# A change to a kernel

A Trainium2 kernel in raw Bass. Each change is traced through the code before it is run; then its result is given, and at the end why.

## The inputs

From the reference program:

~~~python
D_MODEL = 1024
BATCH = 1
SEQ = 512
DEPTH = 2
DEC_BATCH = 8
DEC_SEQ = 1
PAST_LEN = 2048
PAGE_SIZE = 128
N_A_LAYERS = DEPTH // 2
N_B_LAYERS = DEPTH - N_A_LAYERS
SSM_GROUP = 16
SSM_GROUPS = D_MODEL // SSM_GROUP
SSM_STATE = 64
DT_MIN = 0.001
DT_MAX = 0.1
N_HEADS = 16
QK_NOPE = 64
QK_ROPE = 32
V_HEAD = 64
Q_LORA = 512
KV_LORA = 256
ROPE_THETA = 10000.0
Q_BLOCK = 128
SM_SCALE = 1.0 / math.sqrt(QK_NOPE + QK_ROPE)
NEG_INF = -1e30
PEER_HEADS = 8
N_KEYS = 128
N_EXPERTS = N_KEYS * N_KEYS
PEER_D_KEY = 256
PEER_TOPK = 16
PEER_TOKEN_BLOCK = 128
EPS = 1e-6
kernel_name = "yoco_s5_mla_peer_adaln_step"
~~~

The reference program's inputs, by name, type and shape:

~~~text
x_prompt: float32 [1, 512, 1024]
x_sample: float32 [8, 1, 1024]
state_ssm_re: float32 [1, 8, 64, 64]
state_ssm_im: float32 [1, 8, 64, 64]
cache_kv_latent: float32 [160, 128, 256]
cache_k_rope: float32 [160, 128, 32]
page_table: int32 [8, 16]
c_prompt: float32 [1, 1024]
c_sample: float32 [8, 1024]
w_mod: float32 [2, 1024, 6144]
b_mod: float32 [2, 6144]
g_norm: float32 [2, 2, 1024]
ssm_a_re: float32 [1, 64, 64]
ssm_a_im: float32 [1, 64, 64]
ssm_log_dt: float32 [1, 64]
ssm_b_re: float32 [1, 64, 64, 16]
ssm_b_im: float32 [1, 64, 64, 16]
ssm_c_re: float32 [1, 64, 16, 64]
ssm_c_im: float32 [1, 64, 16, 64]
ssm_d: float32 [1, 1024]
ssm_w_glu: float32 [1, 1024, 2048]
w_mod_kv: float32 [1024, 2048]
b_mod_kv: float32 [2048]
g_kv_norm: float32 [1024]
w_dkv: float32 [1024, 256]
g_ckv: float32 [256]
w_kr: float32 [1024, 32]
w_ukv: float32 [256, 16, 128]
w_dq: float32 [1, 1024, 512]
g_cq: float32 [1, 512]
w_uq: float32 [1, 512, 1536]
w_o: float32 [1, 1024, 1024]
peer_w_q: float32 [2, 1024, 2048]
peer_keys: float32 [2, 8, 2, 128, 128]
peer_u: float32 [2, 16384, 1024]
peer_v: float32 [2, 16384, 1024]
w_mod_final: float32 [1024, 2048]
b_mod_final: float32 [2048]
g_final: float32 [1024]
~~~

## The kernel

This version passes the check below. Parts that the changes do not touch are left out, as marked.

~~~python
from contextlib import ExitStack
import numpy as np
import concourse.bass as bass
from concourse import mybir
F32 = mybir.dt.float32
I32 = mybir.dt.int32
U32 = mybir.dt.uint32
ALU = mybir.AluOpType
ACT = mybir.ActivationFunctionType
AX = mybir.AxisListType
P = 128
D = 1024
KD = D // P
SEQ = 512
NTILE = SEQ // P
NB = 8
NC9 = 1 + NB
EPS = 1e-6
G = 64
GP = 16
N = 64
TC = 8
CH = SEQ // TC
UC = CH + 2 * NB
RG = 16
PH = 8
N_KEYS = 128
TOPK = 16
HQ = PH * 2 * P
N_EXP = N_KEYS * N_KEYS
RING = 6
# ... lines 32 to 38 left out
KVL = 256
PAST = 2048
SM_SCALE = QKD ** -0.5
NR = G // RG
MB = 512
NMB = 32
# ... lines 45 to 47 left out
def program(nc, a):
    with ExitStack() as ctx:
        sem_names = {}
        def sem(name):
            sem_names[name] = ctx.enter_context(nc.semaphore(name))
            return sem_names[name]
        ARENA = 53200
        arena = ctx.enter_context(nc.sbuf_tensor("arena", [P, ARENA], F32))
        psum = ctx.enter_context(nc.psum_tensor("psum", [P, 8, 512], F32))
        def at(off, n, p0=0, p1=P):
            assert off + n <= ARENA, (off, n)
            return arena[p0:p1, off:off + n]
        def scratch(name, shape):
            return nc.dram_tensor(name, shape, F32, kind="Internal").ap()
        mod_dram = scratch("mod_rows", (NC9, NMB * MB))
        hs_dram = scratch("s5_sample_in", (NB, D))
        x1_dram = scratch("x_after_mixer", (SEQ, D))
        x1s_dram = scratch("xs_after_mixer", (NB, D))
# ... lines 66 to 70 left out
        IDENT = o; o += P
# ... lines 72 to 77 left out
        MODB = o; o += 2 * MB
# ... lines 79 to 84 left out
        CL = o; o += G * (TC + 1) * GP
        TOEP = o; o += G * P
        BL = o; o += G * P
        MINB = o; o += 2 * RG * P
        U2 = o; o += G * UC
        HX = o; o += G * (CH + NB)
        SJ = o; o += CH * 2 * (G // 2) + NB * 2 * (G // 2)
        H5 = o; o += (TC // 2) * D
        MA = o; o += D
        MS = o; o += D
# ... lines 95 to 105 left out
        ident = at(IDENT, P)
# ... lines 107 to 117 left out
        ksb = [at(KSB + i * RG * P, RG * P, 0, GP).rearrange("p (g m) -> p g m", g=RG) for i in range(2)]
        sj = at(SJ, CH * G).rearrange("p (c k g) -> p c k g", c=CH, k=2)
        si = at(SJ + CH * G, NB * G).rearrange("p (k g b) -> p k g b", k=2, g=G // 2)
# ... lines 121 to 127 stand in the diff
        b_re, b_im, c_re, c_im = (par[:, 3 * G + i * D:3 * G + (i + 1) * D].rearrange("p (g q) -> p g q", g=G)
                                  for i in range(4))
        t9 = (TC + 1) * G
# ... lines 131 to 162 left out
        s_x5 = sem("chunk_rows_loaded")
# ... lines 164 to 167 left out
        s_rld = [sem(f"rows_loaded{i}") for i in range(2)]
# ... lines 169 to 174 left out
        s_mm = sem("s5_round_products")
# ... lines 176 to 181 left out
        s_hx = sem("states_placed")
        s_gelu = sem("gelu_ready")
        s_wglu = sem("glu_weights_loaded")
        s_lw = sem("late_weights_loaded")
        s_zt = sem("glu_transposes")
        s_zc = sem("glu_transposes_copied")
        s_gm = sem("glu_products")
# ... lines 189 to 206 stand in the diff
        WHO = {"u": "A", "k": "A", "m": "A", "i": "V", "y": "V"}
        round_no = {key: n for n, key in enumerate(ROUNDS)}
        copied = {}
        for who in "AV":
            mine = [key for key in ROUNDS if WHO[key[0]] == who]
            for n, key in enumerate(mine):
                copied[key] = (who, n + 1)
        def wait_copied(eng, key):
            who, n = copied[key]
            eng.wait_ge(s_evA if who == "A" else s_evV, n)
        def half(n):
            return psum[:, 4 * (n % 2):4 * (n % 2) + 4, :]
        def pairs(eng, first, last, pair):
# ... lines 220 to 222 left out
            with eng.Fori(first // 2 + (first == 0), last // 2) as i:
                for b in range(2):
# ... lines 225 to 235 stand in the diff
        WQ = o; o += KD * HQ
        KEYS = o; o += 2 * PH * P
        RINGP = o; o += RING * 2 * D
        XT = o; o += 2 * D
        HT = o; o += 2 * D
        HTR = o; o += D
        PTMP = HTR
        QT = o; o += 2 * 4 * P
        PMOD = o; o += 6 * D
        SSB = o; o += 2 * PH * P
# ... lines 246 to 258 left out
        assert IDXP + 2 * P <= R32_END
        FMOD = o; o += 2 * D
# ... lines 261 to 266 stand in the diff
            q = 32 * (2 * (t % 2) + c)
            return psum[q:q + 32, i, :]
        def sums_read(t):
            return sum(8 if k % 5 < 4 else 1 for k in range(t + 1))
        wq = at(WQ, KD * HQ).rearrange("p (m k n) -> p m k n", m=4, k=KD)
# ... lines 272 to 274 left out
        htr = at(HTR, D).rearrange("p (k t) -> p k t", k=KD)
        ssb = at(SSB, 2 * PH * P).rearrange("p (h n) -> p h n", h=2 * PH)
        diag = at(DIAG, RING * 32).rearrange("p (r n) -> p r n", r=RING)
        iota16, sel8, eye32 = at(IOTA, TOPK), at(SEL, NB), at(EYE, 32)
        idx_dram = nc.dram_tensor("sample_idx", (NB, P), I32, kind="Internal").ap()
        gw_dram = scratch("sample_gates", (NB, P))
# ... lines 281 to 287 stand in the diff
        s_pq = sem("query_products")
        s_pqc = sem("queries_copied")
        s_ps = sem("key_scores")
        s_psc = sem("key_scores_copied")
# ... lines 292 to 294 left out
        s_g = sem("gates_ready")
# ... lines 296 to 308 left out
        def heads_of(t):
            return PH if t % 5 < 4 else PH // 4
        def slots_of(t):
            return P if t % 5 < 4 else SGRP
        def slot_no(t, m):
            layer, b = divmod(t, 5)
            return layer * (NTILE * P + SGRP) + b * P + m
        def peer_plan(layer):
            t0 = 5 * layer
            plan = []
            def prep(t, extra, m0):
# ... lines 320 to 330 left out
                for m in range(4):
                    for q in range(4):
                        extra[m0 + 11 + 5 * m + q].append(("query", t, m, q))
                    extra[m0 + 16 + 5 * m].append(("queried", t, m))
                    extra[m0 + 18 + 5 * m].append(("score", t, m))
# ... lines 336 to 342 stand in the diff
            for b in range(5):
# ... lines 344 to 357 stand in the diff
                    extra[5].append(("added", t - 1))
                    if layer:
# ... lines 360 to 370 stand in the diff
                    extra[at_].append(("shift", t + 1, 0, heads))
                    extra[at_ + 1].append(("exps", t + 1, 0, heads))
                    extra[at_ + 2].append(("gates", t + 1, 0, heads))
# ... lines 374 to 379 left out
        PLAN = [peer_plan(layer) for layer in range(2)]
        NORMS = ([("s5", 0)] + [("peer0", step[1]) for step in PLAN[0] if step[0] == "squares"]
                 + [("attention", j) for j in range(5)]
# ... lines 383 to 390 stand in the diff
        WDQ = o; o += KD * QL
        WUQ = o; o += (QL // P) * NH * QKD
# ... lines 393 to 396 left out
        SUB = o; o += 1 + NB
# ... lines 398 to 412 left out
        MH = o; o += 2 * D
# ... lines 414 to 431 left out
        CKR = [MHT + D, CK[1] + ROWK, CK[2] + ROWK]
# ... lines 433 to 539 left out
        def _(sp):
# ... lines 541 to 555 left out
            x5v = a["x_prompt"].rearrange("(c s j) d -> s c (j d)", s=2, j=TC // 2)
# ... lines 557 to 581 left out
            for r in range(NR):
                wait_copied(sp, ("k", r))
                for s in range(TC):
                    sp.dma_start(toep[GP * s:GP * (s + 1), RG * r:RG * (r + 1), GP * s:P],
                                 ksb[r % 2][:, :, 0:P - GP * s]).then_inc(s_toep[r], 16)
            wait_copied(sp, ("i", NR - 1))
            for r in range(NR):
                sp.wait_ge(s_toep[r], 16 * TC)
            mod_loads(MOD_ONE, NMB, MOD_PLACES[1])
# ... lines 591 to 621 stand in the diff
                             ).then_inc(s_pmod, 16)
                sp.dma_start(at(PMOD + 3 * D, 3 * D, 0, NB), mod_dram[1:NC9, c0:c0 + 3 * D]).then_inc(s_pmod, 16)
                sp.dma_start(at(PTMP, D), a["g_norm"][2 * layer + 1:2 * layer + 2, :].partition_broadcast(P)
                             ).then_inc(s_pmod, 16)
            def final_loads():
                sp.dma_start(at(FMOD, 2 * D), mod_dram[0:1, 14 * D:16 * D].partition_broadcast(P)
                             ).then_inc(s_mm1, 16)
                sp.dma_start(at(FG, D), a["g_final"].partition_broadcast(P)).then_inc(s_mm1, 16)
# ... lines 630 to 636 stand in the diff
                stage = f"peer{layer}"
                def load(t):
                    b = t % 5
                    if t % 5 >= 2:
                        sp.wait_ge(s_xn, out_no(t - 2))
                    src = x_in[P * b:P * (b + 1)] if b < 4 else xs_in
                    sp.dma_start(at(XT + (t % 2) * D, D, 0, rows_of(t)), src).then_inc(s_rld[t % 2], 16)
                def store(t):
                    b = t % 5
                    sp.wait_ge(s_xn, out_no(t) + layer)
                    dst = x_out[P * b:P * (b + 1)] if b < 4 else xs_out
# ... lines 648 to 661 stand in the diff
                for b in range(5):
                    t = t0 + b
                    if b == 3 and layer:
                        sp.wait_ge(s_ph, t + 1)
                        sp.dma_start(at(FMODS, 2 * D, 0, NB), mod_dram[1:NC9, 14 * D:16 * D]).then_inc(s_mm1, 16)
                    if b == 3 and meanwhile:
                        meanwhile()
                    if b == 3:
                        ts_ = t0 + 4
                        sp.wait_ge(s_ph, ts_ + 1)
                        sp.dma_start(ph_dram, at(HT + (ts_ % 2) * D, D, 0, NB)).then_inc(s_shs, 16)
# ... lines 673 to 713 left out
            def attention_sync():
# ... lines 715 to 765 left out
                for i in range(2):
                    sp.wait_ge(s_rst[i], row_no(STORES, "residual", 4 - i))
                    sp.wait_ge(s_kvs[i], 32 * (3 - i))
            def attention_store(j):
# ... lines 770 to 776 stand in the diff
            peer_tiles(1, x3_dram, x3s_dram, a["out_y_p"], a["out_y_s"])
        @block.gpsimd
        def _(pool):
            n = [0]
            def link(ins):
                n[0] += 1
                ins.then_inc(pool_step, 1)
                pool.wait_ge(pool_step, n[0])
# ... lines 785 to 803 left out
            pool.memset(u2[:, :, CH:UC], 0.0).then_inc(s_tz, 1)
            def gather(t, m, ix):
                n_ = slot_no(t, m)
# ... lines 807 to 812 stand in the diff
                for t in range(5 * layer, 5 * layer + 4):
                    idx = at(IDXP + (t % 2) * P, P).bitcast(I32)
                    for m in range(P):
                        if m % TOPK == 0:
                            pool.wait_ge(s_idx, 8 * t + m // TOPK + 1)
                        gather(t, m, idx[:, m:m + 1])
                ixs = at(IXS, SGRP).bitcast(I32)
                pool.wait_ge(s_sld, 16 * (layer + 1))
                for m in range(SGRP):
                    gather(5 * layer + 4, m, ixs[:, m:m + 1])
            def attention_pool():
# ... lines 824 to 827 left out
                rows = at(SUB + 1, NB).bitcast(I32)
# ... lines 829 to 850 left out
        def _(act):
            n = [0]
            def link(ins):
                n[0] += 1
                ins.then_inc(act_step, 1)
                act.wait_ge(act_step, n[0])
# ... lines 857 to 887 left out
            for key in [k for k in ROUNDS if WHO[k[0]] == "A"]:
# ... lines 889 to 900 left out
                elif kind == "k":
                    if r >= 2:
                        act.wait_ge(s_toep[r - 2], 16 * TC)
                    ins = act.activation(ksb[r % 2].rearrange("p (b g) m -> p b (g m)", b=4), ps[0:GP], ACT.Copy)
                else:
                    if r >= 2:
                        act.wait_ge(s_mm, round_no[("i", r - 2)] + 1)
                    ins = act.activation(minb[r % 2].rearrange("p (b g) m -> p b (g m)", b=4), ps, ACT.Copy)
                ins.then_inc(s_evA, 1)
            mod_evac(MOD_ONE, NMB)
            act.wait_ge(s_scd, 1)
# ... lines 912 to 940 stand in the diff
                R = rows_of(t)
                act.wait_ge(s_ms, norm_no(f"peer{t // 5}", t % 5))
                act.activation(stat[0:R, 2 + t % 2:3 + t % 2], stat[0:R, 2 + t % 2:3 + t % 2], ACT.Sqrt
                               ).then_inc(s_rt, 1)
            def peer_turned(t):
                R = rows_of(t)
                act.wait_ge(s_pt, t + 1)
                if t >= 7:
                    act.wait_ge(s_rst[t % 2], row_no(STORES, "peer1", t - 7))
                act.activation(htr[:, :, 0:R], psum[:, 4:6, :].rearrange("p b (k t) -> p (b k) t", k=4)[:, :, 0:R],
                               ACT.Copy).then_inc(s_ptc, 1)
# ... lines 952 to 973 left out
            def sample_scored(t):
                act.wait_ge(s_ps, 4 * t + 4)
                act.wait_ge(s_idx, 8 * (t - 1) + 2)
                act.activation(ssb[:, 0:4, :].rearrange("p h n -> p (h n)"), psum[:, 6, :], ACT.Copy
                               ).then_inc(s_psc, 4)
            def peer_exps(t, h0, h1):
                R = P
                bv = at(BV + h0 * TOPK, (h1 - h0) * TOPK, 0, R)
                act.wait_ge(s_bv, exp_no(t, h0))
                act.activation(bv, bv, ACT.Exp).then_inc(s_ex, 1)
            def expert_weight(t, m):
# ... lines 985 to 987 left out
                act.wait_ge(s_dots, n_ + 1)
# ... lines 989 to 997 stand in the diff
                    if m == 0:
                        act.wait_ge(s_gs, 16 * (t // 5 + 1))
                    gate_ = at(GS + m, 1)
                act.activation(wcol, col, ACT.Copy, scale=gate_).then_inc(s_gl, 1)
                act.wait_ge(s_gl, 2 * n_ + 2)
                if t % 5 < 4:
                    act.activation(diag[:, n_ % RING, :], eye32, ACT.Copy, scale=wcol).then_inc(s_dg, 1)
                else:
                    act.activation(diag[:, n_ % RING, 0:NB], sel8, ACT.Copy, scale=wcol).then_inc(s_dg, 1)
# ... lines 1007 to 1015 left out
            def peer_act(layer):
                for what, *which in PLAN[layer]:
# ... lines 1018 to 1035 left out
                    elif what == "slot":
                        expert_weight(*which)
                    elif what == "fsquares":
# ... lines 1039 to 1044 stand in the diff
                act.wait_ge(s_rld[j % 2], row_no(LOADS, "attention", j))
                act.wait_ge(s_mmr, 1)
# ... lines 1047 to 1151 left out
        def _(dve):
            n = [0]
            def link(ins):
                n[0] += 1
                ins.then_inc(vec, 1)
                dve.wait_ge(vec, n[0])
            def tt(out, x, y, op):
                link(dve.tensor_tensor(out, x, y, op))
# ... lines 1160 to 1249 left out
            for gp in range(2):
                rows = slice(64 * gp, 64 * gp + 64)
# ... lines 1252 to 1283 left out
            for r in range(NR):
# ... lines 1285 to 1287 left out
                for k in range(2):
                    for gp in range(2):
                        src = ps[64 * k:64 * k + 64, :, gp:4:2, :]
                        rows = slice(64 * gp, 64 * gp + 64)
# ... lines 1292 to 1338 left out
            for gp in range(2):
                dve.tensor_copy(hxv[64:P, gp], hpv[64 * gp:64 * gp + 64, 1]).then_inc(s_hx, 1)
            for r in range(NR):
                no = round_no[("y", r)]
                dve.wait_ge(s_mm, no + 1)
                ps = half(no).rearrange("p b (g t q) -> p (b g) t q", g=4, t=TC)
                for s in range(2):
                    yv = h5[64 * s:64 * s + 64, RG * r:RG * (r + 1)]
# ... lines 1347 to 1367 stand in the diff
                dve.wait_ge(s_sq, norm_no(f"peer{t // 5}", t % 5))
                dve.tensor_scalar(st, stat[0:R, t % 2:t % 2 + 1], 1.0 / D, EPS, ALU.mult, ALU.add
                                  ).then_inc(s_ms, 1)
            def peer_norm(t):
                R = rows_of(t)
                st = stat[0:R, 2 + t % 2:3 + t % 2]
                x, h = at(XT + (t % 2) * D, D, 0, R), at(HT + (t % 2) * D, D, 0, R)
                sc = at(PMOD + (D if R == P else 4 * D), D, 0, R)
# ... lines 1376 to 1381 stand in the diff
                R = rows_of(t)
                h, sh = at(HT + (t % 2) * D, D, 0, R), at(PMOD + (0 if R == P else 3 * D), D, 0, R)
                dve.tensor_tensor(h, h, sh, ALU.add).then_inc(s_ph, 1)
                dve.wait_ge(s_ph, t + 1)
            def best16(chains, half):
                steps = (lambda x, v, i: dve.max(v[:, 0:8], x), lambda x, v, i: dve.max_index(i[:, 0:8], v[:, 0:8], x),
# ... lines 1388 to 1490 left out
            def final_norm(t):
# ... lines 1492 to 1497 left out
                if j == 4:
                    dve.wait_ge(s_mm1, 96 + 48)
                    sc = at(mods + D, D, 0, R)
# ... lines 1501 to 1503 left out
                dve.wait_ge(s_pq, 4 * min(t + 2, 10))
                if j:
                    dve.wait_ge(s_rst[(t - 1) % 2], row_no(STORES, "peer1", j - 1))
                link(dve.reciprocal(st, st))
                stt(y, x, st, at(mods + D, D, 0, R), ALU.mult, ALU.mult)
            def final_shifted(t):
                j, R = t - 5, rows_of(t)
# ... lines 1511 to 1528 stand in the diff
                    elif what == "norm":
                        peer_norm(*which)
                    elif what == "shifted":
# ... lines 1532 to 1538 left out
                    elif what == "slot":
                        expert_dot(*which)
                    elif what == "out":
# ... lines 1542 to 1547 stand in the diff
                        final_norm(*which)
                    elif what == "shifted_out":
                        final_shifted(*which)
# ... lines 1551 to 1743 left out
            def attention_out(j):
                R = rows5(j)
                x = at(MX + (j % 2) * D, D, 0, R)
                ga = at(MH + (0 if j < 4 else D), D, 0, R)
# ... lines 1748 to 1757 left out
        def _(pe):
# ... lines 1759 to 1781 left out
            for no, (kind, r) in enumerate(ROUNDS):
# ... lines 1783 to 1803 left out
                for gl in range(RG):
                    g = RG * r + gl
                    bank, slot = gl // 4, gl % 4
# ... lines 1807 to 1819 left out
                    else:
                        out = ps[0:CH + NB, bank, P * slot:P * (slot + 1)]
# ... lines 1822 to 1850 stand in the diff
                if half_ == 0:
                    pe.wait_ge(s_ph, t + 1)
                    if t:
                        pe.wait_ge(s_pqc, 4 * t)
# ... lines 1855 to 1859 left out
            def peer_query(t, m, q):
                R = rows_of(t)
                if q == 0:
                    if m < 2:
# ... lines 1864 to 1876 stand in the diff
            def peer_score(t, m):
                R = rows_of(t)
                n_ = 4 * t + m
                pe.wait_ge(s_pqc, n_ + 1)
                if n_ >= 2:
                    pe.wait_ge(s_psc, n_ - 1)
# ... lines 1883 to 1908 left out
            def expert_value(t, m):
# ... lines 1910 to 1914 left out
                if t % 5 < 4:
                    for c in range(2):
                        for i in range(4):
                            rows = slice(32 * i, 32 * i + 32)
# ... lines 1919 to 1928 left out
                    pe.sem_inc(s_yp, 1)
            def peer_pe(layer):
# ... lines 1931 to 1936 stand in the diff
                        peer_score(*which)
                    elif what == "squery":
                        sample_query(*which)
# ... lines 1940 to 2250 left out
~~~

## The check

Each version is built for the chip and then run in the instruction-level simulator with its race detector on. The run must end, and the outputs must be finite and agree with the reference within bounds. A version can fail by a data race, a semaphore race, a deadlock, NaN or inf, wrong values, a read of memory that it has not written, or a refusal by the build. The simulator fills memory that was never written with NaN and refuses most reads of bytes that still belong to an earlier tile.

## Change 1, to the kernel above

~~~diff
--- before.py
+++ after.py
@@ -121,7 +121,8 @@
         hpx = at(HPX, (CH + 1) * 3 * (G // 2)).rearrange("p (c m) -> p c m", c=CH + 1)
         h5 = at(H5, (TC // 2) * D).rearrange("p (g j q) -> p g j q", g=G, j=TC // 2)
         x5 = at(U2, (TC // 2) * D).rearrange("p (j d) -> p j d", j=TC // 2)
-        z5 = at(SJ, (TC // 2) * D).rearrange("p (j d) -> p j d", j=TC // 2)
+        Z5 = BL + D
+        z5 = at(Z5, (TC // 2) * D).rearrange("p (j d) -> p j d", j=TC // 2)
         mod_a, mod_s = at(MA, D), at(MS, D)
         par = at(PARAM, NPAR)
         a_re, a_im, log_dt = par[:, 0:G], par[:, G:2 * G], par[:, 2 * G:3 * G]
@@ -189,18 +190,20 @@
         s_sg = sem("glu_gate_ready")
         s_ga = sem("glu_block_ready")
         s_x1 = sem("mixer_out_ready")
+        s_x1r = sem("mixer_inputs_loaded")
         s_out = sem("outputs_stored")
         def norm_no(stage, j):
             return NORMS.index((stage, j)) + 1
-        LATE_GLU, LATE_Q, LATE_HEADS = 16, (48, 128), 96
+        LATE_GLU, LATE_Q, LATE_HEADS = 16, (64, 144), 112
         LOADS = ("peer0", "attention", "residual", "peer1")
         STORES = ("peer0", "residual", "peer1")
         def row_slot(stage, j):
             return (j + (stage == "peer1")) % 2
         def row_no(passes, stage, j):
             slot = row_slot(stage, j)
-            before = sum(row_slot(q, m) == slot for q in passes[:passes.index(stage)] for m in range(5))
-            return 16 * (before + sum(row_slot(stage, m) == slot for m in range(j + 1)))
+            mine = [(q, m) for q in passes[:passes.index(stage) + 1] for m in range(5 if q != stage else j + 1)
+                    if row_slot(q, m) == slot and not (passes is LOADS and q == "peer0" and m < 2)]
+            return 16 * len(mine)
         ROUNDS = ([("u", r) for r in range(NR)] + [("k", r) for r in range(NR)]
                   + [("m", 0), ("m", 1), ("i", 0), ("m", 2), ("i", 1), ("m", 3), ("i", 2), ("i", 3)]
                   + [("y", r) for r in range(NR)])
@@ -225,11 +228,6 @@
                     pair(i, b)
         hpv = hpx[:, 0:CH, :].rearrange("p c (k g) -> p k g c", k=3)
         hxv = hx[:, :, 0:CH].rearrange("p (g two) c -> p two g c", two=2)
-        zt = [at(U2 + i * D, D).rearrange("p (k t) -> p k t", k=KD) for i in range(2)]
-        gate = [at(U2 + 2 * D + i * 256, 256) for i in range(2)]
-        glu_t = [at(U2 + 2 * D + 512 + i * D, D) for i in range(2)]
-        QW = KD * MB
-        wglu_at = [at(MINB, QW)] + [at(CL + q * QW, QW) for q in range(3)]
         scan_tmp = at(MA, 4 * HALF)
         sj_tmp = at(MA + 4 * HALF, HALF * NB).rearrange("p (g b) -> p g b", g=HALF)
         o = FIXED_END
@@ -261,6 +259,35 @@
         FG = o; o += D
         HSP = o; o += D
         assert o <= ARENA, o
+        QW = KD * MB
+        assert Z5 == RINGP
+        WGLU0 = MINB
+        WGLU = [WQ + 3 * QW, WQ, WQ + QW, WQ + 2 * QW]
+        WQ0 = [RINGP, RINGP + QW, RINGP + 2 * QW, WQ + 3 * QW]
+        ZT = PMOD + 2 * D
+        X1 = [XT, XT + D, HT + D, FMOD]
+        X1S, GA, GAS = MS, MA, MODB
+        GATE = MS + D
+        GLUT = GATE + 2 * 256
+        ZTS = GLUT + 256
+        assert ZTS + KD * NB <= ARENA and FMOD + D <= MA and ZT + 4 * D <= SSB
+        wide = lambda off: at(off, QW).rearrange("p (k n) -> p k n", k=KD)
+        ztk = at(ZT, KD * SEQ).rearrange("p (k t) -> p k t", k=KD)
+        ztv = at(ZT, KD * SEQ).rearrange("p (k c s j) -> p j k s c", k=KD, c=CH, s=2)
+        zts = at(ZTS, KD * NB).rearrange("p (k t) -> p k t", k=KD)
+        gate = [at(GATE + i * 256, 256) for i in range(2)]
+        glut = at(GLUT, 256)
+        UNITS = [(0, q) for q in range(4)]
+        for q in (1, 2, 3, 0):
+            UNITS += [(j, q) for j in (1, 2, 3)] + ([(4, None)] if q == 1 else [])
+        SAMPLE_UNIT = UNITS.index((4, None))
+        def unit_bank(u):
+            return u if u < 4 else 4 + u % 4
+        def units_done(q):
+            return max(UNITS.index((3, q)), SAMPLE_UNIT) + 1
+        X1_ORDER = [0, 4, 1, 2, 3]
+        def x1_no(j):
+            return X1_ORDER.index(j) + 1
         def rows_of(t):
             return P if t % 5 < 4 else NB
         def acc_of(t, i, c):
@@ -281,7 +308,6 @@
         ph_dram = scratch("peer_sample_in", (NB, D))
         s_pw = sem("peer_weights_loaded")
         s_pmod = sem("peer_mods_loaded")
-        s_pmr = sem("peer_mods_ready")
         s_ph = sem("peer_input_ready")
         s_pt = sem("peer_input_transposed")
         s_ptc = sem("peer_transposes_copied")
@@ -336,7 +362,8 @@
                     extra[m0 + 20 + 5 * m].append(("scored", t, m))
             first = [[] for _ in range(64)]
             prep(t0, first, 0)
-            for steps in first[:21]:
+            ahead = 21 if layer else 26
+            for steps in first[:ahead]:
                 plan += steps
             plan += [("top", t0, 0, part) for part in range(6)]
             plan += [("shift", t0, 0, 1), ("exps", t0, 0, 1), ("gates", t0, 0, 1)]
@@ -344,14 +371,30 @@
                 t = t0 + b
                 extra = [[] for _ in range(slots_of(t))]
                 if b == 0:
-                    for m, steps in enumerate(first[21:36]):
+                    for m, steps in enumerate(first[ahead:36]):
                         extra[m // 3] += steps
                     for h in range(1, PH):
                         for part in range(6):
-                            extra[6 * h + part - 5].append(("top", t0, h, part))
-                        extra[6 * h].append(("shift", t0, h, h + 1))
-                        extra[6 * h + 1].append(("exps", t0, h, h + 1))
-                        extra[6 * h + 2].append(("gates", t0, h, h + 1))
+                            m = 6 * (h - 1) + part
+                            m = 1 + m if layer or m < 6 else 7 + int(1.5 * (m - 6))
+                            extra[m].append(("top", t0, h, part))
+                        extra[m].append(("shift", t0, h, h + 1))
+                        extra[m + 1].append(("exps", t0, h, h + 1))
+                        extra[m + 2].append(("gates", t0, h, h + 1))
+                    if layer == 0:
+                        for u in range(4, len(UNITS)):
+                            m = 4 * (u - 3)
+                            for piece in range(4):
+                                extra[m + piece].append(("glu", u, piece))
+                            extra[m + 4].append(("gate", u))
+                            extra[m + 5].append(("gsum", u))
+                        extra[100].append(("smods",))
+                if t == 1:
+                    for m in range(12):
+                        extra[1 + int(1.3 * m)].append(("top", t, 6 + m // 6, m % 6))
+                    extra[16].append(("shift", t, 6, 8))
+                    extra[17].append(("exps", t, 6, 8))
+                    extra[18].append(("gates", t, 6, 8))
                 if b:
                     for i in range(4):
                         extra[1 + i].append(("out", t - 1, i))
@@ -360,11 +403,11 @@
                         for m, what in enumerate(("fsquares", "fmeans", "froots", "final", "shifted_out")):
                             extra[min(6 + m, slots_of(t) - 1)].append((what, t - 1))
                 if b < 4:
-                    at_ = 40 if b == 0 else 10
+                    at_ = 58 if t == 0 else 40 if b == 0 else 10
                     prep(t + 1, extra, at_)
                     at_ += 22 if b < 3 else 30
-                    gap = 1.3 if b == 0 else 1.5 if b == 3 else 1.75
-                    heads = heads_of(t + 1)
+                    gap = 1.25 if t == 0 else 1.3 if b == 0 else 1.5 if b == 3 else 1.75
+                    heads = 6 if t == 0 else heads_of(t + 1)
                     for m in range(6 * heads):
                         extra[at_ + int(gap * m)].append(("top", t + 1, *divmod(m, 6)))
                     at_ += int(gap * 6 * heads)
@@ -383,8 +426,9 @@
                  + [("peer1" if step[0] == "squares" else "final", step[1] - 5) for step in PLAN[1]
                     if step[0] in ("squares", "fsquares")])
         EXPS = [step for plan in PLAN for step in plan if step[0] == "exps"]
+        CHOSEN = [step[1:3] for step in EXPS]
         def exp_no(t, h0):
-            return [step[1:3] for step in EXPS].index((t, h0)) + 1
+            return CHOSEN.index((t, h0)) + 1
         KVC = KVL + ROPE
         o = FIXED_END
         WDKV = o; o += KD * KVC
@@ -591,31 +635,54 @@
             for b in range(2):
                 sp.wait_ge(s_modmm[b], NMB)
             sp.dma_start(hx[:, :, CH:CH + NB], a["state_x"]).then_inc(s_st0, 16)
-            sp.dma_start(wglu_at[0], a["w_glu"][:, 0:QW]).then_inc(s_wglu, 16)
+            sp.dma_start(at(WGLU0, QW), a["w_glu"][:, 0:QW]).then_inc(s_wglu, 16)
             sp.wait_ge(s_scd, 1)
             sp.dma_start(a["out_ssm_p"], hpx[:, CH, 0:2 * HALF]).then_inc(s_out, 16)
             sp.wait_ge(s_scd, 2)
             sp.dma_start(a["out_ssm_s"], at(SJ + CH * G, NB * G)).then_inc(s_out, 16)
-            wait_copied(sp, ("y", NR - 1))
-            sp.wait_ge(s_wglu, 16)
-            for q in range(1, 4):
-                sp.dma_start(wglu_at[q], a["w_glu"][:, QW * q:QW * (q + 1)]).then_inc(s_lw if q == 1 else s_wglu, 16)
-            sp.wait_ge(s_out, 32)
-            for s in range(2):
-                sp.dma_start(at(BL, 4 * D, 64 * s, 64 * s + 64), x5v[s]).then_inc(s_x5, 16)
-            sp.dma_start(at(BL + 4 * D, D, 0, NB), a["x_sample"]).then_inc(s_x5, 16)
-            sp.dma_start(at(BL + 5 * D, D, 0, NB), mod_dram[1:NC9, 2 * D:3 * D]).then_inc(s_x5, 16)
-            sp.dma_start(mod_a, mod_dram[0:1, 2 * D:3 * D].partition_broadcast(P)).then_inc(s_x5, 16)
-            x1v = x1_dram.rearrange("(c s j) d -> s j c d", s=2, j=TC // 2)
-            for j in range(TC // 2):
-                sp.wait_ge(s_x1, j + 1)
-                for s in range(2):
-                    sp.dma_start(x1v[s, j], at(BL + j * D, D, 64 * s, 64 * s + 64)).then_inc(s_out, 16)
-            sp.wait_ge(s_x1, 5)
-            sp.dma_start(x1s_dram, at(BL + 4 * D, D, 0, NB)).then_inc(s_out, 16)
-            sp.wait_ge(s_out, 32 + 16 * 9)
             for b in range(2):
                 sp.wait_ge(s_modst[b], 16 * (NMB // 2))
+            sp.dma_start(at(GA, D), mod_dram[0:1, 2 * D:3 * D].partition_broadcast(P)).then_inc(s_x5, 16)
+            sp.dma_start(at(GAS, D, 0, NB), mod_dram[1:NC9, 2 * D:3 * D]).then_inc(s_x1r, 16)
+            sp.wait_ge(s_wglu, 16)
+            sp.wait_ge(s_mm, len(ROUNDS))
+            for q in (1, 2):
+                sp.dma_start(at(WGLU[q], QW), a["w_glu"][:, QW * q:QW * (q + 1)]
+                             ).then_inc(s_lw if q == 1 else s_wglu, 16)
+            sp.dma_start(at(X1[0], D), a["x_prompt"][0:P]).then_inc(s_x5, 16)
+            sp.dma_start(at(PMOD, 2 * D), mod_dram[0:1, 3 * D:5 * D].partition_broadcast(P)).then_inc(s_pmod, 16)
+            sp.dma_start(at(PTMP, D), a["g_norm"][1:2, :].partition_broadcast(P)).then_inc(s_pmod, 16)
+            sp.dma_start(at(WGLU[3], QW), a["w_glu"][:, QW * 3:QW * 4]).then_inc(s_wglu, 16)
+            sp.wait_ge(s_out, 32)
+            sp.dma_start(at(KEYS, 2 * PH * P), a["peer_keys"][0]).then_inc(s_pw, 16)
+            for m in range(4):
+                if m == 0:
+                    sp.wait_ge(s_zt, 4)
+                if m == 1:
+                    sp.wait_ge(s_gm, 2)
+                sp.dma_start(at(WQ0[m], QW), a["peer_wq"][0][:, QW * m:QW * (m + 1)]
+                             ).then_inc(s_lw if m else s_pw, 16)
+            for j in (1, 2, 3):
+                sp.dma_start(at(X1[j], D), a["x_prompt"][P * j:P * (j + 1)]).then_inc(s_x1r, 16)
+            sp.wait_ge(s_zt, 5)
+            sp.dma_start(at(X1S, D, 0, NB), a["x_sample"]).then_inc(s_x1r, 16)
+            sp.wait_ge(s_pq, 4)
+            sp.dma_start(at(WGLU[0], QW), a["w_glu"][:, 0:QW]).then_inc(s_wglu, 16)
+            def glu_beside_experts():
+                for m, q in enumerate((1, 2, 3, 0)):
+                    sp.wait_ge(s_gm, units_done(q))
+                    peer_weights(0, m)
+                    if m == 1:
+                        sp.wait_ge(s_x1, x1_no(4))
+                        sp.dma_start(x1s_dram, at(X1S, D, 0, NB)).then_inc(s_out, 16)
+                for j in (2, 3):
+                    sp.wait_ge(s_x1, x1_no(j))
+                    sp.dma_start(x1_dram[P * j:P * (j + 1)], at(X1[j], D)).then_inc(s_out, 16)
+                sp.dma_start(at(PMOD + 2 * D, D), mod_dram[0:1, 5 * D:6 * D].partition_broadcast(P)
+                             ).then_inc(s_pmod, 16)
+                sp.dma_start(at(PMOD + 3 * D, 3 * D, 0, NB), mod_dram[1:NC9, 3 * D:6 * D]).then_inc(s_pmod, 16)
+                sp.wait_ge(s_out, 32 + 48)
+                sp.dma_start(at(HSP, D, 0, NB), a["g_norm"][1:2, :].partition_broadcast(NB)).then_inc(s_pmod, 16)
             def peer_loads(layer):
                 c0 = (layer * 6 + 3) * D
                 sp.dma_start(at(PMOD, 3 * D), mod_dram[0:1, c0:c0 + 3 * D].partition_broadcast(P)
@@ -630,7 +697,7 @@
             def peer_weights(layer, m):
                 n_ = KD * HQ // 4
                 sp.dma_start(at(WQ + m * n_, n_), a["peer_wq"][layer][:, m * n_:(m + 1) * n_]
-                             ).then_inc(s_pw if m < 2 else s_lw, 16)
+                             ).then_inc(s_pw if m < 2 or layer == 0 else s_lw, 16)
             def peer_keys(layer):
                 sp.dma_start(at(KEYS, 2 * PH * P), a["peer_keys"][layer]).then_inc(s_pw, 16)
             def peer_tiles(layer, x_in, xs_in, x_out, xs_out, meanwhile=None):
@@ -648,14 +715,11 @@
                     sp.dma_start(dst, at(FOUT if layer else HT + (t % 2) * D, D, 0, rows_of(t))
                                  ).then_inc(s_rst[t % 2], 16)
                 t0 = 5 * layer
-                load(t0)
-                load(t0 + 1)
                 if layer == 0:
-                    for m in range(4):
-                        peer_weights(0, m)
-                        if m == 0:
-                            peer_keys(0)
+                    glu_beside_experts()
                 else:
+                    load(t0)
+                    load(t0 + 1)
                     peer_weights(1, 2)
                     peer_weights(1, 3)
                     final_loads()
@@ -770,7 +834,6 @@
                 sp.wait_ge(s_x3, j + 1)
                 dst = x3_dram[P * j:P * (j + 1)] if j < 4 else x3s_dram
                 sp.dma_start(dst, at(MX + (j % 2) * D, D, 0, rows5(j))).then_inc(s_rst[j % 2], 16)
-            peer_loads(0)
             peer_tiles(0, x1_dram, x1s_dram, x2_dram, x2s_dram, attention_weights)
             attention_sync()
             peer_loads(1)
@@ -807,6 +870,8 @@
                 r = n_ % RING
                 if n_ >= RING:
                     pool.wait_ge(freed[r], n_ // RING)
+                else:
+                    pool.wait_ge(s_pq, n_ // 2 + 1)
                 pool.indirect_dma_start(ring[r], None, a[f"peer_uv{t // 5}"],
                                         bass.IndirectOffsetOnAxis(ap=ix, axis=0)).then_inc(landed[r], 16)
             def peer_gathers(layer):
@@ -912,29 +977,35 @@
             act.wait_ge(s_modmm[1], NMB)
             for gp in range(2):
                 act.activation(hxv[0:64, gp], hpv[64 * gp:64 * gp + 64, 0], ACT.Copy).then_inc(s_hx, 1)
-            wait_copied(act, ("y", NR - 1))
             act.wait_ge(s_out, 32)
-            for j in range(TC // 2):
-                act.activation(z5[:, j, :].rearrange("p (g q) -> p g q", g=G), h5[:, :, j, :], ACT.Gelu_apprx_tanh).then_inc(s_gelu, 1)
+            act.wait_ge(s_hx, 4)
+            for r in range(NR):
+                wait_copied(act, ("y", r))
+                act.activation(z5[:, :, RG * GP * r:RG * GP * (r + 1)].rearrange("p j (g q) -> p j g q", g=RG),
+                               h5[:, RG * r:RG * (r + 1)].rearrange("p g j q -> p j g q"), ACT.Gelu_apprx_tanh
+                               ).then_inc(s_gelu, 1)
             act.activation(at(MS, D, 0, NB), at(MS, D, 0, NB), ACT.Gelu_apprx_tanh).then_inc(s_gelu, 1)
-            for j in range(5):
-                rows = P if j < 4 else NB
+            for j in (0, 2):
                 act.wait_ge(s_zt, j + 1)
-                if j >= 2:
-                    act.wait_ge(s_gm, 4 * (j - 1))
-                act.activation(zt[j % 2][:, :, 0:rows],
-                               psum[:, 2 * (j % 2):2 * (j % 2) + 2, :].rearrange(
-                                   "p b (k t) -> p (b k) t", k=4)[:, :, 0:rows], ACT.Copy).then_inc(s_zc, 1)
-                for q in range(4):
-                    m = 4 * j + q
-                    act.wait_ge(s_gm, m + 1)
-                    if m >= 2:
-                        act.wait_ge(s_ga, m - 1)
-                    act.activation(gate[m % 2][0:rows], psum[0:rows, 4 + m % 2, 256:512],
-                                   ACT.Sigmoid).then_inc(s_sg, 1)
+                act.activation(ztv[:, j], psum[:, 2 * j:2 * j + 2, :].rearrange(
+                    "p b (k s c) -> p (b k) s c", k=4, s=2), ACT.Copy).then_inc(s_zc, 1)
+            def glu_gate(u):
+                act.wait_ge(s_gm, u + 1)
+                if u >= 2:
+                    act.wait_ge(s_ga, u - 1)
+                act.activation(gate[u % 2], psum[:, unit_bank(u), 256:512], ACT.Sigmoid).then_inc(s_sg, 1)
+            for u in range(4):
+                glu_gate(u)
+            act.wait_ge(s_zt, 5)
+            act.activation(zts, psum[:, 6, 0:KD * NB].rearrange("p (k t) -> p k t", k=KD), ACT.Copy).then_inc(s_zc, 1)
             def peer_squares(t):
                 R = rows_of(t)
-                act.wait_ge(s_rld[t % 2], row_no(LOADS, f"peer{t // 5}", t % 5))
+                if t < 2:
+                    act.wait_ge(s_x1, x1_no(t))
+                    if t:
+                        act.wait_ge(s_ga, len(UNITS))
+                else:
+                    act.wait_ge(s_rld[t % 2], row_no(LOADS, f"peer{t // 5}", t % 5))
                 act.activation(psum[0:R, 4:6, :].rearrange("p b n -> p (b n)"), at(XT + (t % 2) * D, D, 0, R), ACT.Square,
                                accum_out=stat[0:R, t % 2:t % 2 + 1]).then_inc(s_sq, 1)
             def peer_roots(t):
@@ -989,9 +1060,7 @@
                 act.activation(col, col, ACT.Gelu_apprx_tanh).then_inc(s_gl, 1)
                 act.wait_ge(s_gl, 2 * n_ + 1)
                 if t % 5 < 4:
-                    if m == 0:
-                        act.wait_ge(s_g, exp_no(t, 0))
-                    if t % 5 == 0 and m and m % TOPK == 0:
+                    if m % TOPK == 0 and (t, m // TOPK) in CHOSEN:
                         act.wait_ge(s_g, exp_no(t, m // TOPK))
                     gate_ = at(PG + (t % 2) * P + m, 1)
                 else:
@@ -1039,6 +1108,8 @@
                         final_squares(*which)
                     elif what == "froots":
                         final_roots(*which)
+                    elif what == "gate":
+                        glu_gate(*which)
             def input_squares(j):
                 R = rows5(j)
                 x = at(MX + (j % 2) * D, D, 0, R)
@@ -1347,21 +1418,46 @@
                     tt(yv, yv, ps[0:64, :, 4 * s:4 * s + 4, :], ALU.add)
                 ys = at(MS + RG * GP * r, RG * GP, 0, NB).rearrange("p (g q) -> p g q", g=RG)
                 dve.tensor_tensor(ys, ys, ps[64:64 + NB, :, 0, :], ALU.add).then_inc(s_evV, 1)
-            dve.wait_ge(s_x5, 48 + 16 * 5)
-            for j in range(5):
-                rows = P if j < 4 else NB
-                tb = glu_t[j % 2]
-                for q in range(4):
-                    m = 4 * j + q
-                    dve.wait_ge(s_sg, m + 1)
-                    dve.tensor_tensor(tb[0:rows, 256 * q:256 * (q + 1)], psum[0:rows, 4 + m % 2, 0:256],
-                                      gate[m % 2][0:rows], ALU.mult).then_inc(s_ga, 1)
-                dve.wait_ge(s_ga, 4 * (j + 1))
-                ga = mod_a if j < 4 else at(BL + 5 * D, D, 0, NB)
-                tt(tb[0:rows], tb[0:rows], ga, ALU.mult)
-                xr = at(BL + j * D, D, 0, rows)
-                dve.tensor_tensor(xr, xr, tb[0:rows], ALU.add).then_inc(s_x1, 1)
-                dve.wait_ge(s_x1, j + 1)
+            for j in (1, 3):
+                dve.wait_ge(s_zt, j + 1)
+                dve.tensor_copy(ztv[:, j], psum[:, 2 * j:2 * j + 2, :].rearrange(
+                    "p b (k s c) -> p (b k) s c", k=4, s=2)).then_inc(s_zc, 1)
+            def peer_mods(layer, rows, gain):
+                sc = at(PMOD + (D if rows == P else 4 * D), D, 0, rows)
+                return dve.scalar_tensor_tensor(out=sc, in0=sc, scalar=1.0, in1=at(gain, D, 0, rows), op0=ALU.add,
+                                                op1=ALU.mult)
+            dve.wait_ge(s_pmod, 32)
+            link(peer_mods(0, P, PTMP))
+            dve.wait_ge(s_x5, 48 + 32)
+            def glu_sum(u):
+                j, q = UNITS[u]
+                if u == 4:
+                    dve.wait_ge(s_x1r, 16 * 5)
+                dve.wait_ge(s_sg, u + 1)
+                quarters = range(4) if j == 4 else (q,)
+                for c in quarters:
+                    rows = slice(0, P) if j < 4 else slice(32 * c, 32 * c + NB)
+                    y = glut if j < 4 else at(GLUT, 256, 0, NB)
+                    ga = at((GA if j < 4 else GAS) + 256 * c, 256, 0, P if j < 4 else NB)
+                    x = at(X1[j] + 256 * c, 256) if j < 4 else at(X1S + 256 * c, 256, 0, NB)
+                    ins = dve.tensor_tensor(y, psum[rows, unit_bank(u), 0:256], gate[u % 2][rows], ALU.mult)
+                    if c == quarters[-1]:
+                        ins.then_inc(s_ga, 1)
+                        dve.wait_ge(s_ga, u + 1)
+                    else:
+                        link(ins)
+                    tt(y, y, ga, ALU.mult)
+                    ins = dve.tensor_tensor(x, x, y, ALU.add)
+                    if c == quarters[-1] and (j == 4 or (j, q) == [unit for unit in UNITS if unit[0] == j][-1]):
+                        ins.then_inc(s_x1, 1)
+                        dve.wait_ge(s_x1, x1_no(j))
+                    else:
+                        link(ins)
+            for u in range(4):
+                glu_sum(u)
+            def sample_mods():
+                dve.wait_ge(s_pmod, 80)
+                link(peer_mods(0, NB, HSP))
             def peer_means(t):
                 R = rows_of(t)
                 st = stat[0:R, 2 + t % 2:3 + t % 2]
@@ -1376,6 +1472,8 @@
                 dve.wait_ge(s_rt, norm_no(f"peer{t // 5}", t % 5))
                 if 2 <= t < 5:
                     dve.wait_ge(s_rst[t % 2], row_no(STORES, "peer0", t - 2))
+                if t == 1:
+                    dve.wait_ge(s_out, 32 + 48)
                 link(dve.reciprocal(st, st))
                 stt(h, x, st, sc, ALU.mult, ALU.mult)
             def peer_shifted(t):
@@ -1511,18 +1609,10 @@
                 y = at(FOUT, D, 0, R)
                 dve.tensor_tensor(y, y, at(FMOD if j < 4 else FMODS, D, 0, R), ALU.add).then_inc(s_xn, 1)
             def peer_dve(layer):
-                t0 = 5 * layer
-                dve.wait_ge(s_pmod, 48 * (layer + 1))
-                for m in (1, 4):
-                    R = P if m == 1 else NB
-                    sc = at(PMOD + m * D, D, 0, R)
-                    ins = dve.scalar_tensor_tensor(out=sc, in0=sc, scalar=1.0, in1=at(PTMP, D, 0, R), op0=ALU.add,
-                                                   op1=ALU.mult)
-                    if m == 1:
-                        link(ins)
-                    else:
-                        ins.then_inc(s_pmr, 1)
-                dve.wait_ge(s_pmr, layer + 1)
+                if layer:
+                    dve.wait_ge(s_pmod, 80 + 48)
+                    link(peer_mods(1, P, PTMP))
+                    link(peer_mods(1, NB, PTMP))
                 for what, *which in PLAN[layer]:
                     if what == "means":
                         peer_means(*which)
@@ -1542,6 +1632,10 @@
                         peer_out(*which)
                     elif what == "added":
                         peer_added(*which)
+                    elif what == "gsum":
+                        glu_sum(*which)
+                    elif what == "smods":
+                        sample_mods()
                     elif what == "fmeans":
                         final_means(*which)
                     elif what == "final":
@@ -1822,29 +1916,54 @@
                         pe.matmul(out, u2[:, g, 0:CH + NB], toep[:, g, :], start=True, stop=False)
                         ins = pe.matmul(out, hx[:, g, :], cl[:, g, 1:TC + 1, :], start=False, stop=True)
                 ins.then_inc(s_mm, 1)
-            wait_copied(pe, ROUNDS[-1])
-            for j in range(5):
-                rows = P if j < 4 else NB
-                z = z5[:, j, :] if j < 4 else at(MS, D, 0, NB)
-                pe.wait_ge(s_gelu, j + 1)
-                if j >= 2:
-                    pe.wait_ge(s_zc, j - 1)
-                for k in range(KD):
-                    ins = pe.transpose(psum[:, 2 * (j % 2) + k // 4, P * (k % 4):P * (k % 4) + rows],
-                                       z[:, P * k:P * (k + 1)], ident[0:rows, 0:rows])
+            def glu_turn(j, k):
+                return pe.transpose(psum[:, 2 * j + k // 4, P * (k % 4):P * (k % 4 + 1)],
+                                    z5[:, j, P * k:P * (k + 1)], ident)
+            pe.wait_ge(s_gelu, 3)
+            for j in range(2):
+                for k in range(6):
+                    glu_turn(j, k)
+            pe.wait_ge(s_gelu, 4)
+            for j in range(4):
+                for k in range(6 if j < 2 else 0, KD):
+                    ins = glu_turn(j, k)
                 ins.then_inc(s_zt, 1)
-                pe.wait_ge(s_zc, j + 1)
-                for q in range(4):
-                    m = 4 * j + q
-                    if m < 3:
-                        pe.wait_ge(*((s_wglu, 16), (s_lw, LATE_GLU), (s_wglu, 48))[m])
-                    if m >= 2:
-                        pe.wait_ge(s_ga, m - 1)
-                    wglu = wglu_at[q].rearrange("p (k n) -> p k n", k=KD)
-                    for k in range(KD):
-                        ins = pe.matmul(psum[0:rows, 4 + m % 2, :], zt[j % 2][:, k, 0:rows],
-                                        wglu[:, k, :], start=(k == 0), stop=(k == KD - 1))
+            def glu_piece(u, piece, pieces=4):
+                j, q = UNITS[u]
+                if piece == 0:
+                    if u == 0:
+                        pe.wait_ge(s_zc, 4)
+                        pe.wait_ge(s_wglu, 16)
+                    if u == 1:
+                        pe.wait_ge(s_lw, LATE_GLU)
+                    if u == 2:
+                        pe.wait_ge(s_wglu, 48)
+                    if u == 4:
+                        pe.wait_ge(s_pqc, 4)
+                        pe.wait_ge(s_psc, 4)
+                    if u == SAMPLE_UNIT:
+                        pe.wait_ge(s_zc, 5)
+                        pe.wait_ge(s_wglu, 64)
+                    if u >= 8:
+                        pe.wait_ge(s_ga, u - 3)
+                n_ = KD // pieces
+                for k in range(n_ * piece, n_ * (piece + 1)):
+                    if j == 4:
+                        for c in range(4):
+                            ins = pe.matmul(psum[32 * c:32 * c + NB, unit_bank(u), :], zts[:, k, :],
+                                            wide(WGLU[c])[:, k, :], start=(k == 0), stop=(k == KD - 1))
+                    else:
+                        w = wide(WGLU0 if u == 0 else WGLU[q])
+                        ins = pe.matmul(psum[:, unit_bank(u), :], ztk[:, k, P * j:P * (j + 1)], w[:, k, :],
+                                        start=(k == 0), stop=(k == KD - 1))
+                if piece == pieces - 1:
                     ins.then_inc(s_gm, 1)
+            for u in range(4):
+                glu_piece(u, 0, 1)
+            pe.wait_ge(s_gelu, 5)
+            for k in range(KD):
+                ins = pe.transpose(psum[:, 6, NB * k:NB * (k + 1)], at(MS + P * k, P, 0, NB), ident[0:NB, 0:NB])
+            ins.then_inc(s_zt, 1)
             def peer_turn(t, half_):
                 R = rows_of(t)
                 h = at(HT + (t % 2) * D, D, 0, R)
@@ -1864,13 +1983,13 @@
                         pe.wait_ge(s_ptc, t + 1)
                     else:
                         pe.wait_ge(s_pqc, 4 * t + m - 1)
-                    if m == 0 and t % 5 == 0:
-                        pe.wait_ge(s_pw, 48 * (t // 5 + 1))
-                    if m == 2 and t % 5 == 0:
+                    if m == 0 and t in (0, 1, 5):
+                        pe.wait_ge(s_pw, {0: 32, 1: 96, 5: 144}[t])
+                    if (t, m) in ((0, 1), (5, 2)):
                         pe.wait_ge(s_lw, LATE_Q[t // 5])
                 for k in range(KD):
                     ins = pe.matmul(psum[:, 4 + m % 2, P * q:P * q + R],
-                                    wq[:, m, k, P * q:P * (q + 1)], htr[:, k, 0:R],
+                                    (wq[:, m, k] if t else wide(WQ0[m])[:, k])[:, P * q:P * (q + 1)], htr[:, k, 0:R],
                                     start=(k == 0), stop=(k == KD - 1))
                 if q == 3:
                     ins.then_inc(s_pq, 1)
@@ -1931,6 +2050,8 @@
                 for what, *which in PLAN[layer]:
                     if what == "turn":
                         peer_turn(*which)
+                    elif what == "glu":
+                        glu_piece(*which)
                     elif what == "query":
                         peer_query(*which)
                     elif what == "score":
~~~

### Trace

1. Hunks in order.
- z5 moves from SJ to BL+D.
- New `s_x1r`; LATE constants and `row_no` change; the old zt/gate/glu_t/wglu_at views go.
- New aliases WGLU, WQ0, ZT, X1, X1S, GA, GAS, GATE, GLUT, ZTS, and the UNITS list.
- `s_pmr` is dropped. The plan gains glu/gate/gsum/smods steps, splits tile 1's heads 6+2, and adds `CHOSEN`.
- SP loads are rewritten; tile-0/1 loads are skipped in layer 0.
- Pool waits on `s_pq`; ACT gelu goes by round; DVE gains `glu_sum`; PE gains `glu_piece` on banks 0-3 and then 4-7.

2. Layout in floats from RINGP. `assert Z5 == RINGP` gives BL = RINGP-1024.
- MINB is 7168-11264, U2 to 16384, HX to 20992, SJ to 25600, H5 to 29696, MA to 30720, MS to 31744.
- The peer side has the ring 0-12288, XT to 14336, HT to 16384, HTR to 17408, QT to 18432, PMOD to 24576, then SSB.
- WQ (16384) plus KEYS (2048) lie before RINGP, so WQ equals CL's start (CL 9216, TOEP 8192, BL).
- ZT is 20480-24576, so `ZT + 4 * D <= SSB` holds exactly.

3. z5 (0-4096) lies in BL. Do y rounds still run while ACT writes it? They read `u2`, `toep`, `hx`, `cl`; TOEP ends at BL, so there is no overlap. Each gelu follows `wait_copied(act, ("y", r))`, and h5's slices are disjoint by r.

4. PE dropped `wait_copied(pe, ROUNDS[-1])`. There are 20 rounds; y2 is number 18 (banks 0-3) and y3 is 19 (banks 4-7). The early transposes j=0,1 write banks 0-3 after `s_gelu` 3, so y2 was read. Their k 0-5 cover columns 0-767, rounds 0-2 exactly. Banks 4-7 wait for `s_gelu` 4.

5. ZT overwrites HX's tail and SJ. The ssm store is covered by ACT's `s_out` 32 before gelu, and DVE's copies follow through s_gelu and s_zt. Token order: z5's partition is s·64+c, and ztv maps (c s j) to natural order, matching `a["x_prompt"][0:P]`.

6. First weights. WGLU[1..3] overwrite CL/TOEP after `s_mm` = len(ROUNDS). `s_lw` 16 can only be WGLU[1], since WQ0[1] waits `s_gm` 2. WQ0[0] covers z5 and waits `s_zt` 4. WQ0[1] and WQ0[2] cover WGLU0 (7168-11264); `s_gm` 2 means unit 0 finished. WGLU[0] replaces WQ0[3] after `s_pq` 4.

7. Counts.
- s_lw: 16+48 = 64, +48 = 112, +32 = 144.
- s_pw: 32, +64 = 96, +48 = 144.
- s_pmod: 32, 80, 128. s_x5: 48+32. s_x1r: 16+48+16 = 80.
- s_wglu: 16, 48, 64, the last load held until s_pq 4.
- s_out: 32+48.
All match their waits. Any later fixed s_out constant is in left-out lines.

8. UNITS has 17 entries: 0-3 for j=0; 4-6, sample 7, 8-10, 11-13, 14-16. `units_done` gives 8, 11, 14, 17, and each `peer_weights(0, m)` overwrites just the quarter whose last reader that is. x1 order: j=0 at 3, j=4 at 7, then 14, 15, 16, matching X1_ORDER.

9. Banks of units 4-16 are 4+u%4. Tile 0's last query is in extra[1], its score in extra[2], scored in extra[3]; unit 4 starts at 4 with waits `s_pqc` 4 and `s_psc` 4. Unit u≥8 needs `s_ga` u-3, which is unit u-4 read. The last gsum is at 57; tile 1's prep starts at 58, where squares wait `s_ga` 17. Banks 0-3 pass to expert sums only after DVE's dots, which follow glu_sum 0-3 in DVE order.

10. Does score t=0 write bank 6 before ACT copied `zts`? PE reaches it only after `s_ptc` 1, incremented by ACT's later peer_turned; the Trainium skill states ACT's queue is strict FIFO. The copy therefore precedes it.

11. The sample unit interleaves four groups in one bank, each started at k=0. Would one start clear another's bits? The Trainium skill gives the zero region as bank × written quadrant; outputs begin at 0/32/64/96, so accumulation survives. The 128-partition sigmoid reads rows outside the eight, but bank 7 was fully written by tile 0's key scores, so the stale values are finite and glu_sum uses only the eight rows. In DVE only gate is an SBUF input beside PSUM; the following ops start at partition 0.

12. Deadlock? Gathers 0-5 wait s_pq 1,1,2,2,3,3. PE issues m=0..2 within the 26 leading steps, so slots 0 and 1 need no query that is planned later. Slot n covers 2048 floats, so the wait frees exactly the WQ0 half it overwrites. gate(u) at 4u-8 needs gsum(u-2) at 4u-15; glu u at 4u-12 needs gsum(u-4) at 4u-23. Tile 1's query at 69 needs s_pw 96, after unit 16 at 55. smods at 100 needs stores made after 57.

13. Plan bounds. Head 7's tops in tile 0 end at 7+52 = 59. Tile 1's six heads run 80-123, then 125, 126, 127, inside 128. Heads 6-7 end at 15 of tile 1, gates 18; slot 96 waits through CHOSEN (1,6). Tile 2's scored step is at 30, later than those tops.

14. Stores and reuse. HT+D holds X1[2]; norm t=1 waits s_out 80. PMOD+2D (over ZT) loads after s_x1 5. HSP loads after s_out 80, when MA, MS and gate are dead. X1S loads over MS after `s_zt` 5. GAS over MODB waits both s_modst. The scan's last use of MA before s_scd 2, and whether a peer buffer sits on MODB, are in left-out lines. row_no drops exactly the two skipped loads.

15. No fault was found in the printed lines. The riskiest access is the WQ0/ring aliasing, closed by `pe`-driven `s_pq` and `s_gm` waits. Unseen aliases leave some doubt about a race, but the forecast is that the version passes.

Verdict before the run: it passes the check (chance of passing: 77 in 100).

### Result

The version passed the check. It also gave the right result on a Trainium2 chip.

## Why change 1 passed

A near version failed with a semaphore race:

~~~text
SemaphoreRace: SP (I-273) increments semaphore 148:late_weights_loaded from 16 to 32 and is not ordered after PE (I-20281)'s wait for it >= 16, which can be met by SP (I-262) (incremented it to 16) and also by this update: on hardware the wait may pass after either.
~~~

From that version to this one:

~~~diff
--- before.py
+++ after.py
@@ -660,5 +660,5 @@
                     sp.wait_ge(s_zt, 4)
                 if m == 1:
-                    sp.wait_ge(s_gm, 1)
+                    sp.wait_ge(s_gm, 2)
                 sp.dma_start(at(WQ0[m], QW), a["peer_wq"][0][:, QW * m:QW * (m + 1)]
                              ).then_inc(s_lw if m else s_pw, 16)
~~~

The most fragile place is the shared count on `s_lw` ("late_weights_loaded"). `WGLU[1]` raises it to 16; the `WQ0[1]` load, the first to raise it through `.then_inc(s_lw if m else s_pw, 16)`, raises it to 32. PE reads the first level once, at `if u == 1: pe.wait_ge(s_lw, LATE_GLU)` with `LATE_GLU` 16.

The line that keeps this right is `pe.wait_ge`'s counterpart on SP, `sp.wait_ge(s_gm, 2)`. `s_gm` rises at the last matmul of each unit, and unit 1's matmuls come after the wait on `s_lw`. Two units done therefore means the wait has passed.

The near version waited for `s_gm` 1, which unit 0 alone raises, whether or not PE has passed that wait. The increment from 16 to 32 was then ordered neither after the wait nor after the `WGLU[1]` load's increment, so it could meet the wait too, which is what the message reports: SP I-273 against PE I-20281, with I-262 the other increment. The message names no source lines, but I-262 is likely the `WGLU[1]` load, I-273 the `WQ0[1]` load and I-20281 the `u == 1` wait.

For the bytes, 1 suffices: besides the end of `BL`, which is free at `s_mm` and `s_out` 32, `WQ0[1]` overlaps only `WGLU0`, which unit 0 alone reads. The second unit is needed only for the semaphore. The deciding rule is that an increment which could also meet a wait must be ordered after that wait or after the increments that the wait counted; the message reports the missing order after the wait.

The trace in hindsight. Step 6 decided it: "`s_lw` 16 can only be WGLU[1], since WQ0[1] waits `s_gm` 2". It then gave `s_gm` 2 only as proof that unit 0 had finished, and did not say that unit 1's position behind the wait is what makes 2, not 1, necessary.

Step 14 left the scan's last use of MA and any peer buffer on `MODB` to left-out lines, and step 7 left later fixed `s_out` constants to them. The pass settles those for the simulator's checks; the separate chip run gave the right result, without proving every ordering there.

To carry over. When a load is moved earlier and increments a semaphore that another engine still waits on at a lower level, check that the load's own wait proves that lower wait has passed, or that the increments it counts have been made, as well as that the overwritten bytes are free.
